# A change to a kernel

A Trainium2 kernel in raw Bass. Each change is traced through the code before it is run; then its result is given, and at the end why.

## The inputs

From the reference program:

~~~python
D_MODEL = 1024
BATCH = 1
SEQ = 2048
DEPTH = 1
CHUNK = 64
Q_BLOCK = 128
D_MIX = D_MODEL
SB_HEAD_DIM = 64
SB_HEADS = (D_MIX // 2) // SB_HEAD_DIM
SB_W = SB_HEADS * SB_HEAD_DIM
MLA_V_DIM = 64
MLA_HEADS = (D_MIX - SB_W) // MLA_V_DIM
MLA_W = MLA_HEADS * MLA_V_DIM
MLA_NOPE_DIM = 64
MLA_ROPE_DIM = 32
MLA_QK_DIM = MLA_NOPE_DIM + MLA_ROPE_DIM
MLA_Q_RANK = (3 * D_MODEL) // 8
MLA_KV_RANK = D_MODEL // 4
ROPE_BASE = 10000.0
IN_SPLITS = (SB_W, SB_W, SB_W, MLA_Q_RANK, MLA_KV_RANK, MLA_ROPE_DIM)
D_IN = sum(IN_SPLITS)
D_FF = 4 * D_MODEL
LN_EPS = 1e-5
RMS_EPS = 1e-6
DEEPNORM_ALPHA = (2.0 * DEPTH) ** 0.25
DEEPNORM_BETA = (8.0 * DEPTH) ** -0.25
N_MOD = 6
kernel_name = "hybrid_sb_mla_deepnorm_adaln_block"
_drawn_inputs = setup_inputs
def setup_inputs(seed: int = 0) -> dict:
    key = jax.random.key(seed)
    ks = jax.random.split(key, 24)
    f32 = jnp.float32
    nrm = lambda k, shape, s: jax.random.normal(k, shape, f32) * s
    L, D = DEPTH, D_MODEL
    x = jax.random.normal(ks[0], (BATCH, SEQ, D), f32)
    c = jax.random.normal(ks[1], (BATCH, D), f32)
    ln_in_g = 1.0 + nrm(ks[2], (D,), 0.02)
    ln_in_b = nrm(ks[3], (D,), 0.02)
    w_ada = nrm(ks[4], (L, D, N_MOD * D), 0.1 * D ** -0.5)
    b_ada = nrm(ks[5], (L, N_MOD * D), 0.02)
    w_in_qk = nrm(ks[6], (L, D, 2 * SB_W), D ** -0.5)
    w_in_v = nrm(ks[7], (L, D, SB_W), D ** -0.5) * DEEPNORM_BETA
    w_in_lat = nrm(ks[8], (L, D, MLA_Q_RANK + MLA_KV_RANK + MLA_ROPE_DIM), D ** -0.5)
    w_in = jnp.concatenate([w_in_qk, w_in_v, w_in_lat], axis=-1)
    q_norm_g = 1.0 + nrm(ks[9], (L, MLA_Q_RANK), 0.02)
    kv_norm_g = 1.0 + nrm(ks[10], (L, MLA_KV_RANK), 0.02)
    w_uq = nrm(ks[11], (L, MLA_Q_RANK, MLA_HEADS * MLA_QK_DIM), MLA_Q_RANK ** -0.5)
    w_uk = nrm(ks[12], (L, MLA_KV_RANK, MLA_HEADS * MLA_NOPE_DIM), MLA_KV_RANK ** -0.5)
    w_uv = nrm(ks[13], (L, MLA_KV_RANK, MLA_HEADS * MLA_V_DIM), MLA_KV_RANK ** -0.5) * DEEPNORM_BETA
    w_ukv = jnp.concatenate([w_uk, w_uv], axis=-1)
    w_o = nrm(ks[14], (L, D_MIX, D), D_MIX ** -0.5) * DEEPNORM_BETA
    ln1_g = 1.0 + nrm(ks[15], (L, D), 0.02)
    ln1_b = nrm(ks[16], (L, D), 0.02)
    w_up = nrm(ks[17], (L, D, D_FF), D ** -0.5)
    w_down = nrm(ks[18], (L, D_FF, D), D_FF ** -0.5) * DEEPNORM_BETA
    ln2_g = 1.0 + nrm(ks[19], (L, D), 0.02)
    ln2_b = nrm(ks[20], (L, D), 0.02)
    return {"x": x, "c": c, "ln_in_g": ln_in_g, "ln_in_b": ln_in_b,
            "w_ada": w_ada, "b_ada": b_ada, "w_in": w_in,
            "q_norm_g": q_norm_g, "kv_norm_g": kv_norm_g, "w_uq": w_uq, "w_ukv": w_ukv,
            "w_o": w_o, "ln1_g": ln1_g, "ln1_b": ln1_b,
            "w_up": w_up, "w_down": w_down, "ln2_g": ln2_g, "ln2_b": ln2_b}
def setup_inputs(seed=0):
    import zlib
    import numpy as np
    out = dict(_drawn_inputs(seed))
    spreads = {}
    factors = {'ln_in_b': 2.769,
     'q_norm_g': 8.0,
     'kv_norm_g': 8.0,
     'w_uq': 3.2,
     'ln1_g': 2.744,
     'ln1_b': 2.737,
     'ln2_g': 2.84,
     'ln2_b': 2.95}
    for name, (base, spread) in spreads.items():
        noise = np.random.default_rng([zlib.crc32(name.encode()), seed]).standard_normal(out[name].shape)
        drawn = base * np.exp(spread * noise) if base else spread * noise
        out[name] = __import__('jax').numpy.asarray(drawn.astype(out[name].dtype))
    for name, factor in factors.items():
        out[name] = (out[name] * factor).astype(out[name].dtype)
    return out
~~~

## The kernel

This version passes the check below. Parts that the changes do not touch are left out, as marked.

~~~python
from contextlib import ExitStack
import concourse.bass as bass
from concourse import mybir
ALU = mybir.AluOpType
ACT = mybir.ActivationFunctionType
F32 = mybir.dt.float32
F32R = mybir.dt.float32r
P = 128
SEQ = 2048
D = 1024
KD = D // P
TG = 512
NG = SEQ // TG
TILES = SEQ // P
HEADS = 8
HD = 64
ROPE = 32
QK = HD + ROPE
SBW = HEADS * HD
Q_RANK = 384
KV_RANK = 256
KQ = Q_RANK // P
KV = KV_RANK // P
D_FF = 4 * D
LN_EPS = 1e-5
RMS_EPS = 1e-6
ALPHA = 2.0 ** 0.25
SB_SCALE = HD ** -0.5
MLA_SCALE = QK ** -0.5
MASKED = -1e30
class Chain:
    def __init__(self, eng, sem, base=0, spare=None):
        self.eng, self.sem, self.base, self.spare, self.n = eng, sem, base, spare, 0
    def stand(self):
        self.eng.sem_inc(self.spare, 1)
    def step(self, instruction):
        self.n += 1
        instruction.then_inc(self.sem, 1)
        self.eng.wait_ge(self.sem, self.base + self.n)
class Scope:
    def __init__(self, nc, phase):
        self.nc, self.phase, self.ctx, self.sems = nc, phase, ExitStack(), []
    def __enter__(self):
        return self
    def __exit__(self, *exc):
        self.ctx.__exit__(*exc)
        if self.sems and exc[0] is None:
            self.nc.clear_and_free_semaphores(self.sems)
            self.nc.all_engine_barrier()
    def sb(self, name, shape, dtype=F32):
        return self.ctx.enter_context(self.nc.sbuf_tensor(f"{self.phase}_{name}", shape, dtype))
    def psum(self, name, shape):
        return self.ctx.enter_context(self.nc.psum_tensor(f"{self.phase}_{name}", shape, F32))
    def sem(self, name):
        self.sems.append(self.nc.alloc_semaphore(f"{self.phase}_{name}"))
        return self.sems[-1]
    def block(self):
        return self.ctx.enter_context(self.nc.Block())
def products(pe, out, wh, wl, xh, xl, first, last):
    pe.matmul(out, wh, xh, start=first, stop=False)
    pe.matmul(out, wl, xh, start=False, stop=False)
    return pe.matmul(out, wh, xl, start=False, stop=last)
def layer_norm_moments(nc, own, x, stats, moments):
    nc.vector.bn_stats(stats[:, 0, :], x[:, 0:512])
    own.step(nc.vector.bn_stats(stats[:, 1, :], x[:, 512:1024]))
    own.stand()
    own.step(nc.vector.bn_aggr(moments, stats[:, :, :].rearrange("p a b -> p (a b)")))
def refine_rsqrt(nc, own, rstd, var, root, tmp):
    own.step(nc.vector.reciprocal(rstd, root))
    own.step(nc.vector.tensor_tensor(tmp, rstd, rstd, ALU.mult))
    own.step(nc.vector.scalar_tensor_tensor(out=tmp, in0=tmp, scalar=-0.5, in1=var, op0=ALU.mult, op1=ALU.mult))
    own.step(nc.vector.scalar_tensor_tensor(out=rstd, in0=tmp, scalar=1.5, in1=rstd, op0=ALU.add, op1=ALU.mult))
def phase_modulation(nc, T, W, R):
    with Scope(nc, "m") as s:
        c_col = s.sb("c_col", [P, KD])
        c_sig = s.sb("c_sig", [P, KD])
        c_act = s.sb("c_act", [P, KD])
        gate = s.sb("gate", [1, 2, D])
# ... lines 79 to 84 stand in the diff
        xg = s.sb("xg", [P, 2, D])
        xn = s.sb("xn", [P, 2, D])
        xt = s.sb("xt", [P, 2, KD, P])
        stats = s.sb("stats", [P, 2, 6])
        moments = s.sb("moments", [P, 4, 2])
        var, root, rstd, tmp = (s.sb(n, [P, 4]) for n in ("var", "root", "rstd", "tmp"))
        ps_row = s.psum("ps_row", [P, D])
        ps_t = s.psum("ps_t", [P, 4, 4, P])
        ps_col = s.psum("ps_col", [P, 512])
        c_loaded, gb_loaded = s.sem("c_loaded"), s.sem("gb_loaded")
        w_loaded = [s.sem(f"w_loaded{i}") for i in range(3)]
# ... lines 96 to 103 stand in the diff
        xn_made = s.sem("xn_made")
        x_turned = s.sem("x_turned")
        x_evacuated = s.sem("x_evacuated")
        gate_stored = s.sem("gate_stored")
# ... lines 108 to 114 stand in the diff
            for n, name in enumerate(("ln_in_g", "ln_in_b")):
                sp.dma_start(gb[:, n, :], T[name].rearrange("(a d) -> a d", a=1).to_broadcast([P, D])).then_inc(gb_loaded, 16)
            with sp.Fori(0, 4) as i:
                for b in range(4):
# ... lines 119 to 126 stand in the diff
            act.sem_inc(x_evacuated, 2)
            for a in range(2):
                act.sem_inc(xt_stored[a], 16)
                act.sem_inc(xn_stored[a], 16)
            act.wait_ge(c_loaded, 16)
            nc.scalar.activation(c_sig[:, :], c_col[:, :], ACT.Sigmoid).then_inc(c_sigmoid, 1)
            with act.Fori(0, 4) as i:
                act.wait_ge(var_made, i + 1)
                nc.scalar.activation(root[:, :], var[:, :], ACT.Sqrt).then_inc(root_made, 1)
                for b in range(4):
                    a = b % 2
                    act.wait_ge(x_turned, i * 4 + b + 3)
                    act.dma_start(W["xn"][bass.ds((i * 4 + b) * P, P), :], xn[:, a, :]).then_inc(xn_stored[a], 16)
                    act.wait_ge(xt_stored[a], i * 32 + (b // 2) * 16 + 16)
                    nc.scalar.activation(xt[:, a, 0:4, :], ps_t[:, 2 * a, :, :], ACT.Copy)
                    nc.scalar.activation(xt[:, a, 4:8, :], ps_t[:, 2 * a + 1, :, :], ACT.Copy).then_inc(x_evacuated, 1)
                    act.wait_ge(x_evacuated, i * 4 + b + 3)
                    act.dma_start(W["xt"].rearrange("(k p) t -> p k t", p=P)[:, :, bass.ds((i * 4 + b) * P, P)], xt[:, a, :, :]).then_inc(xt_stored[a], 16)
            act.wait_ge(mods_taken, 3)
            act.dma_start(W["gate"].rearrange("(a g) d -> a g d", a=1), gate[:, :, :]).then_inc(gate_stored, 16)
            act.wait_ge(gate_stored, 16)
            for a in range(2):
                act.wait_ge(xt_stored[a], 16 + 16 * (TILES // 2))
                act.wait_ge(xn_stored[a], 16 + 16 * (TILES // 2))
        @block.gpsimd
        def _(pool):
            pool.sem_inc(xg_free, 2)
            nc.gpsimd.memset(ones[:, :], 1.0).then_inc(ones_set, 1)
            pool.wait_ge(ones_set, 1)
            nc.gpsimd.affine_select(out=R["ident"][:, :], in_=ones[:, :], compare_op=ALU.is_equal, fill=0.0,
                                    base=0, pattern=[[-1, P]], channel_multiplier=1).then_inc(ident_set, 1)
            nc.gpsimd.affine_select(out=R["ident_r"][:, :], in_=ones[:, :], compare_op=ALU.is_equal, fill=0.0,
                                    base=0, pattern=[[-1, P]], channel_multiplier=1)
            nc.gpsimd.memset(R["zeros"][:, :], 0.0).then_inc(pool_own, 1)
            pool.wait_ge(pool_own, 1)
            nc.gpsimd.affine_select(out=R["strict"][:, :], in_=R["zeros"][:, :], compare_op=ALU.is_gt, fill=MASKED,
                                    base=0, pattern=[[-1, P]], channel_multiplier=1)
            nc.gpsimd.affine_select(out=R["halves"][:, :], in_=R["zeros"][:, 0:64], compare_op=ALU.is_ge, fill=MASKED,
                                    base=-64, pattern=[[0, 64]], channel_multiplier=1)
            pool.wait_ge(gb_loaded, 32)
            with pool.Fori(0, TILES // 2) as i:
                for a in range(2):
                    pool.wait_ge(xg_made, i * 2 + a + 1)
                    pool.wait_ge(xn_stored[a], i * 16 + 16)
                    pool.wait_ge(x_turned, i * 2 + a + 1)
                    nc.gpsimd.tensor_tensor(xn[:, a, :], xg[:, a, :], gb[:, 1, :], ALU.add).then_inc(xn_made, 1)
                    pool.wait_ge(xn_made, i * 2 + a + 1)
                    pool.sem_inc(xg_free, 1)
# ... lines 175 to 185 stand in the diff
                    i = half * 2 + h
                    own = Chain(dve, dve_own, i * OWN + 1, spare)
                    for b in range(4):
                        dve.wait_ge(x_loaded[b], i * 16 + 16)
                        layer_norm_moments(nc, own, x[:, b, :], stats, moments[:, b, :])
                    nc.vector.tensor_scalar(var[:, :], moments[:, :, 1], LN_EPS, None, ALU.add).then_inc(var_made, 1)
                    dve.wait_ge(root_made, i + 1)
                    refine_rsqrt(nc, own, rstd[:, :], var[:, :], root[:, :], tmp[:, :])
                    for b in range(4):
                        own.step(nc.vector.tensor_scalar(xhat[:, :], x[:, b, :], moments[:, b, 0:1], rstd[:, b:b + 1], ALU.subtract, ALU.mult))
                        dve.sem_inc(x_free, 1)
# ... lines 197 to 202 stand in the diff
                nc.vector.tensor_copy(R["shift"][:, bass.ds(half, 1), :], columns[:, 0:1, :])
                nc.vector.tensor_scalar(R["scale"][:, bass.ds(half, 1), :], columns[:, 1:2, :], 1.0, None, ALU.add)
                nc.vector.tensor_scalar(gate[0:1, bass.ds(half, 1), :], ps_row[0:1, :].rearrange("p (a n) -> p a n", a=1), 1.0, None, ALU.add).then_inc(mods_taken, 1)
        @block.tensor
# ... lines 207 to 234 stand in the diff
                        pe.wait_ge(x_evacuated, i * 4 + b + 1)
# ... lines 236 to 241 stand in the diff
    STREAM = len(UNIT_JOB)
    SUM_Q, SUM_KV, V_JOB, Q_JOB, K_JOB, LV_JOB = 9, 12, 16, 20, 28, 32
    STAGED_JOBS = [6, 7, 8, 10, 11, 13, 14, 15] + list(range(16, 36))
    STAGED = len(STAGED_JOBS)
    STAGES = 4
    FIXED = 9
    LAT = KQ + KV
    LATENT_AT, ROTARY_AT = 3 * SBW, 3 * SBW + Q_RANK + KV_RANK
    with Scope(nc, "p") as s:
        xraw = s.sb("xraw", [P, 2, TG])
        hmod = s.sb("hmod", [P, 2, TG])
        hh = s.sb("hh", [P, KD, TG], F32R)
        hl = s.sb("hl", [P, KD, TG], F32R)
        wraw = s.sb("wraw", [P, 2, 1024])
        wh = s.sb("wh", [P, 2, 1024], F32R)
        wl = s.sb("wl", [P, 2, 1024], F32R)
        wvh = s.sb("wvh", [P, KD, SBW], F32R)
        wvl = s.sb("wvl", [P, KD, SBW], F32R)
        wqh = s.sb("wqh", [P, KQ, HEADS, P], F32R)
        wql = s.sb("wql", [P, KQ, HEADS, P], F32R)
        wkh = s.sb("wkh", [P, KV, 1024], F32R)
        wkl = s.sb("wkl", [P, KV, 1024], F32R)
        gains = s.sb("gains", [P, LAT])
        ones = s.sb("ones", [P, P])
        lat = s.sb("lat", [P, LAT, TG])
        lsq = s.sb("lsq", [P, KQ, TG])
        var, root, rstd, tmp = (s.sb(n, [P, TG]) for n in ("var", "root", "rstd", "tmp"))
        lath = s.sb("lath", [P, LAT, TG], F32R)
        latl = s.sb("latl", [P, LAT, TG], F32R)
        table = s.sb("table", [P, SEQ])
        turn = s.sb("turn", [P, 2, TG])
        kr = s.sb("kr", [ROPE, TG])
        stage = s.sb("stage", [P, STAGES, TG])
        seed = s.sb("seed", [1, 16])
        ps = s.psum("ps", [P, BANKS, TG])
        xraw_loaded = [s.sem(f"xraw_loaded{i}") for i in range(2)]
        h_made = s.sem("h_made")
        w_loaded = [s.sem(f"w_loaded{i}") for i in range(2)]
        gains_loaded, table_loaded = s.sem("gains_loaded"), s.sem("table_loaded")
        hh_made, hl_made, wh_made, wl_made, ones_set = (s.sem(n) for n in ("hh_made", "hl_made", "wh_made", "wl_made", "ones_set"))
        job_done = s.sem("job_done")
        bank_free = [s.sem(f"bank_free{i}") for i in range(BANKS)]
        lsq_made, var_made, root_made, latn_made = (s.sem(n) for n in ("lsq_made", "var_made", "root_made", "latn_made"))
        lath_made, latl_made = s.sem("lath_made"), s.sem("latl_made")
        act_staged, dve_staged, kr_made = s.sem("act_staged"), s.sem("dve_staged"), s.sem("kr_made")
        stage_free = s.sem("stage_free")
        kr_free = s.sem("kr_free")
        stored = [s.sem(f"stored{i}") for i in range(2)]
        kr_stored, seed_set = s.sem("kr_stored"), s.sem("seed_set")
        dve_own, spare = s.sem("dve_own"), s.sem("spare")
        block = s.block()
        OWN = 2 * (HEADS + 1) + 4 * 2
        fixed_dmas = [1] * 4 + [3] * 3 + [1] * 2
        unit_dmas = [3 if u == 5 else 1 for u in range(STREAM)]
        def arrived(eng, g, m):
            slot = m % 2
            before = sum(n for j, n in enumerate(fixed_dmas) if j % 2 == slot and j <= m)
            if m >= FIXED:
                per_group = sum(n for u, n in enumerate(unit_dmas) if (FIXED + u) % 2 == slot)
                before += sum(n for u, n in enumerate(unit_dmas) if (FIXED + u) % 2 == slot and u <= m - FIXED)
                eng.wait_ge(w_loaded[slot], g * (16 * per_group) + 16 * before)
            else:
                eng.wait_ge(w_loaded[slot], 16 * before)
        def target(m, high):
            w, v, q, k = (wh, wvh, wqh, wkh) if high else (wl, wvl, wql, wkl)
            if m < 4:
                return v[:, 2 * m:2 * m + 2, :].rearrange("p k n -> p (k n)")
            if m < 7:
                return q[:, m - 4, :, :].rearrange("p h n -> p (h n)")
            if m < FIXED:
                return k[:, m - 7, :]
            return w[:, m % 2, 0:KD * 2 * ROPE] if m - FIXED == 5 else w[:, m % 2, :]
        def raw(m):
            return wraw[:, m % 2, 0:KD * 2 * ROPE] if m - FIXED == 5 else wraw[:, m % 2, :]
        def load_fixed(sp, m):
            done = w_loaded[m % 2]
            if m < 4:
                sp.dma_start(raw(m).rearrange("p (k n) -> p k n", k=2),
                             T["w_in"][0, m * 256:(m + 1) * 256, 2 * SBW:3 * SBW].rearrange("(k p) n -> p k n", p=P)).then_inc(done, 16)
            elif m < 7:
                rows = T["w_uq"][0, (m - 4) * P:(m - 3) * P, :].rearrange("p (h n) -> p h n", n=QK)
                to = raw(m).rearrange("p (h n) -> p h n", n=P)
                sp.dma_start(to[:, :, 0:QK], rows).then_inc(done, 16)
                sp.dma_start(to[:, :, QK:QK + 16], rows[:, :, HD + 16:QK]).then_inc(done, 16)
                sp.dma_start(to[:, :, QK + 16:P], rows[:, :, HD:HD + 16]).then_inc(done, 16)
            else:
                sp.dma_start(raw(m), T["w_ukv"][0, (m - 7) * P:(m - 6) * P, :]).then_inc(done, 16)
        def load_unit(sp, u):
            source = T["w_in"][0].rearrange("(k p) n -> p k n", p=P)
            to = raw(FIXED + u).rearrange("p (k n) -> p k n", k=KD)
            done = w_loaded[(FIXED + u) % 2]
# ... lines 333 to 341 left out
        def _(sp):
            def load_slice(g, k):
                sp.wait_ge(h_made, g * KD + k + 1)
                sp.dma_start(xraw[:, k % 2, :], W["xt"][k * P:(k + 1) * P, bass.ds(g * TG, TG)]).then_inc(xraw_loaded[k % 2], 16)
# ... lines 346 to 356 left out
            sp.dma_start(table[:, :], T["rope"]).then_inc(table_loaded, 16)
            with nc.allow_non_contiguous_dma(reason="five columns of gains"):
                sp.dma_start(gains[:, 0:KQ], T["q_norm_g"][0].rearrange("(k p) -> p k", p=P)).then_inc(gains_loaded, 16)
                sp.dma_start(gains[:, KQ:LAT], T["kv_norm_g"][0].rearrange("(k p) -> p k", p=P)).then_inc(gains_loaded, 16)
# ... lines 361 to 367 left out
        def _(act):
# ... lines 369 to 383 left out
            def to_stage(g, job, rows=P):
# ... lines 385 to 387 left out
                out = nc.scalar.activation(stage[0:rows, n % STAGES, :], ps[0:rows, job % BANKS, :], ACT.Copy)
                if rows == P:
# ... lines 390 to 442 left out
        def _(dve):
# ... lines 444 to 450 left out
            def rotate(own, g, job, lo, out):
                position = bass.ds(g * TG, TG)
                own.step(nc.vector.tensor_tensor(turn[lo:lo + ROPE, 0, :], ps[lo:lo + ROPE, job % BANKS, :], table[lo:lo + ROPE, position], ALU.mult))
                own.step(nc.vector.tensor_tensor(turn[lo:lo + ROPE, 1, :], ps[lo + ROPE:lo + 2 * ROPE, job % BANKS, :], table[lo + ROPE:lo + 2 * ROPE, position], ALU.mult))
                return nc.vector.tensor_tensor(out, turn[lo:lo + ROPE, 0, :], turn[lo:lo + ROPE, 1, :], ALU.add)
            def normalise(own, g, which, first, last, width):
                job = (SUM_Q, SUM_KV)[which]
                dve.wait_ge(job_done, g * JOBS + job + 1)
                nc.vector.tensor_scalar(var[:, :], ps[:, job % BANKS, :], 1.0 / width, RMS_EPS, ALU.mult, ALU.add).then_inc(var_made, 1)
# ... lines 460 to 463 left out
                for j in range(first, last):
                    nc.vector.scalar_tensor_tensor(out=lat[:, j, :], in0=lat[:, j, :], scalar=gains[:, j:j + 1], in1=rstd[:, :],
                                                   op0=ALU.mult, op1=ALU.mult).then_inc(latn_made, 1)
# ... lines 467 to 470 left out
            def group(g, more):
                own = Chain(dve, dve_own, g * OWN)
# ... lines 473 to 503 left out
                assert own.n == OWN
# ... lines 505 to 514 left out
        def _(pool):
            nc.gpsimd.memset(ones[:, :], 1.0).then_inc(ones_set, 1)
# ... lines 517 to 520 left out
            def target_of(g, job):
                tokens = bass.ds(g * TG, TG)
# ... lines 523 to 525 left out
                if job < Q_JOB:
                    return W["v"][bass.ds(g * TG + (job - V_JOB) * P, P), :], P
# ... lines 528 to 531 left out
                return W["lv"][bass.ds(g * TG + (job - LV_JOB) * P, P), :], P
            with pool.Fori(0, NG) as g:
                for n, job in enumerate(STAGED_JOBS):
# ... lines 535 to 538 left out
                    to, rows = target_of(g, job)
                    pool.dma_start(to, stage[0:rows, n % STAGES, :]).then_inc(stored[n % 2], 16)
# ... lines 541 to 544 left out
                    if n == 0:
                        pool.wait_ge(kr_made, g + 1)
                        pool.sem_inc(spare, 1)
                        pool.dma_start(W["lkr"][:, bass.ds(g * TG, TG)], kr[:, :]).then_inc(kr_stored, 16)
# ... lines 549 to 553 left out
        def _(pe):
# ... lines 555 to 557 left out
            def squares_summed(g, job, first, n):
                pe.wait_ge(lsq_made, g * LAT + first + n)
                bank = open_job(g, job)
                for j in range(n):
                    mm = pe.matmul(bank, ones[:, :], lsq[:, j, :], start=(j == 0), stop=(j == n - 1))
                mm.then_inc(job_done, 1)
            pe.wait_ge(ones_set, 1)
            with pe.Fori(0, NG) as g:
# ... lines 566 to 582 left out
                for t in range(4):
                    out = open_job(g, V_JOB + t)
                    rows = slice(t * P, (t + 1) * P)
                    for k in range(KD):
                        mm = products(pe, out, hh[:, k, rows], hl[:, k, rows], wvh[:, k, :], wvl[:, k, :], k == 0, k == KD - 1)
# ... lines 588 to 600 left out
                for t in range(4):
                    out = open_job(g, LV_JOB + t)
                    rows = slice(t * P, (t + 1) * P)
                    for k in range(KV):
                        mm = products(pe, out, lath[:, KQ + k, rows], latl[:, KQ + k, rows], wkh[:, k, 512:1024], wkl[:, k, 512:1024], k == 0, k == KV - 1)
# ... lines 606 to 612 left out
CHUNKS = chunk_base(TILES)
# ... lines 614 to 622 left out
SPLIT_LOW_AT = {k + 2: part for k, part in SPLIT_AT.items()}
# ... lines 624 to 642 left out
class AttentionSide:
# ... lines 644 to 655 left out
        sem = s.sem
# ... lines 657 to 722 left out
    def late_vector(self, dve, y, y_free, H, a, k, begun):
# ... lines 724 to 731 left out
        if sum_:
# ... lines 733 to 735 left out
            nc.vector.tensor_tensor(y[:, :], self.ps_y[0:HD, :], self.y_low[:, :], ALU.add).then_inc(self.y_summed, 1)
    def load_values(self, sp, H, name):
        source = self.W[name].rearrange("(b p) n -> p b n", p=P)
        sp.dma_start(self.v_raw[:, :, :], source[:, :, bass.ds(H * HD, HD)]).then_inc(self.raw_loaded, 16)
    def store(self, sp, y_made, credit, H, group):
        sp.wait_ge(y_made, H * NG + group + 1 + credit)
        sp.dma_start(self.W["yt"][bass.ds(self.row0 + H * HD, HD), group * TG:(group + 1) * TG], self.y[:, :]).then_inc(self.y_stored, 16)
def phase_stick_breaking(nc, T, W, R):
# ... lines 744 to 746 left out
    with Scope(nc, "s") as s:
# ... lines 748 to 759 left out
        keep_made, scanned, ones_set = s.sem("keep_made"), s.sem("scanned"), s.sem("ones_set")
        block = s.block()
        @block.sync
        def _(sp):
            sp.sem_inc(side.y_stored, 16)
            def load(H):
                for half in range(2):
                    sp.dma_start(q_raw[half * HD:(half + 1) * HD, :], W["qk"][bass.ds(H * HD, HD), :]).then_inc(side.raw_loaded, 16)
                    sp.dma_start(k_raw[half * HD:(half + 1) * HD, :], W["qk"][bass.ds(SBW + H * HD, HD), :]).then_inc(side.raw_loaded, 16)
# ... lines 769 to 785 left out
        def _(act):
            def split(H, a, part):
                if part == 0:
                    act.wait_ge(side.raw_loaded, H * 80 + 80)
                to, raw = ((q_stack[a][:, :], q_raw[:, :]), (k_high[a][:, :], k_raw[:, :]), (side.v_halves[a][:, :, 0:HD], side.v_raw[:, :, :]))[part]
# ... lines 791 to 805 left out
            for part in range(3):
                split(0, 0, part)
            over_heads(act, slot)
        @block.vector
        def _(dve):
            def split(H, a, part):
                dve.wait_ge(side.split_high, H * 3 + part + 1)
                low, raw, high = ((q_stack[a][HD:P, :], q_raw[HD:P, :], q_stack[a][HD:P, :]), (k_low[a][:, :], k_raw[:, :], k_high[a][:, :]),
                                  (side.v_halves[a][:, :, HD:P], side.v_raw[:, :, :], side.v_halves[a][:, :, 0:HD]))[part]
# ... lines 815 to 817 left out
            def slot(H, a, k, begun, more):
                side.late_vector(dve, side.y, y_free, H, a, k, begun)
                keep = due(late_chunk(KEEP_LATE), H, a, k, begun)
                if keep:
# ... lines 822 to 832 left out
                    nc.vector.tensor_tensor_scan(later[:, n % SHORT, back], keeps, keeps, start, ALU.mult, ALU.bypass).then_inc(scanned, 1)
                if more and k in SPLIT_LOW_AT:
                    split(H + 1, 1 - a, SPLIT_LOW_AT[k])
            nc.vector.memset(weights[:, :, 512:513], 1.0).then_inc(ones_set, 1)
            dve.wait_ge(ones_set, 1)
            dve.sem_inc(side.low_done, T_BANKS)
            dve.sem_inc(side.y_summed, 1)
            for part in range(3):
                split(0, 0, part)
            over_heads(dve, slot)
        @block.gpsimd
        def _(pool):
            def slot(H, a, k, begun, more):
                if k < CHUNKS:
                    pool.wait_ge(scanned, H * CHUNKS + k + 1)
                    at = side.place(k)
                    nc.gpsimd.tensor_tensor(weights[:, k % RING, at], sig[:, k % SHORT, at], later[:, k % SHORT, at.start + 1:513], ALU.mult).then_inc(weights_made, 1)
# ... lines 850 to 869 left out
def phase_latent_attention(nc, T, W, R):
    EXP_LATE = 4
    RING = 5
    with Scope(nc, "l") as s:
# ... lines 874 to 893 left out
        OWN = CHUNKS + 2 * TILES
        @block.sync
        def _(sp):
            sp.sem_inc(side.y_stored, 16)
            def load(H):
                lq = W["lq"].rearrange("h r t -> (h r) t")
                sp.dma_start(q_raw[:, :], lq[bass.ds(H * QK, QK), :]).then_inc(side.raw_loaded, 16)
                sp.dma_start(k_raw[0:HD, :], W["lk"][bass.ds(H * HD, HD), :]).then_inc(side.raw_loaded, 16)
                sp.dma_start(k_raw[HD:QK, :], W["lkr"]).then_inc(side.raw_loaded, 16)
                side.load_values(sp, H, "lv")
            def turn_inverses(H, group):
                sp.wait_ge(inverse_made, H * TILES + 4 * group + 4)
                rows = W["inverse"][bass.ds(H, 1), group * TG:(group + 1) * TG]
                sp.dma_start(rows.rearrange("a (b p) -> p (a b)", p=P), inverse[:, 4 * group:4 * group + 4], allow_slow_non_contiguous=True).then_inc(inverse_stored, 16)
                sp.wait_ge(inverse_stored, H * (16 * NG) + group * 16 + 16)
                sp.dma_start(inverse_rows[:, group % 2, :], rows.to_broadcast([HD, TG])).then_inc(inverse_loaded[group % 2], 16)
# ... lines 910 to 932 left out
        def _(act):
            def split(H, a, part):
                if part == 0:
                    act.wait_ge(side.raw_loaded, H * 64 + 64)
                to, raw = ((q_high[a][:, :], q_raw[:, :]), (k_high[a][:, :], k_raw[:, :]), (side.v_halves[a][:, :, 0:HD], side.v_raw[:, :, :]))[part]
# ... lines 938 to 951 left out
            for part in range(3):
                split(0, 0, part)
            over_heads(act, slot)
        @block.vector
        def _(dve):
            def own_count(H, qb):
                return H * OWN + chunk_base(qb) + 2 * qb
# ... lines 959 to 961 left out
            def slot(H, a, k, begun, more):
                if k < CHUNKS:
# ... lines 964 to 969 left out
                    if j == length - 1:
# ... lines 971 to 973 left out
                        nc.vector.tensor_scalar(bias[:, qb:qb + 1], row_max[:, :], -MLA_SCALE, None, ALU.mult).then_inc(bias_made, 1)
# ... lines 975 to 990 left out
        def _(pool):
            def split(H, a, part):
                pool.wait_ge(side.split_high, H * 3 + part + 1)
                low, raw, high = ((q_low[a][:, :], q_raw[:, :], q_high[a][:, :]), (k_low[a][:, :], k_raw[:, :], k_high[a][:, :]),
                                  (side.v_halves[a][:, :, HD:P], side.v_raw[:, :, :], side.v_halves[a][:, :, 0:HD]))[part]
                nc.gpsimd.tensor_tensor(low, raw, high.bitcast(F32), ALU.subtract).then_inc(side.split_low, 1)
            def slot(H, a, k, begun, more):
                sum_ = due(Y_AT.get, H, a, k, begun)
                if sum_:
# ... lines 1000 to 1003 left out
                    nc.gpsimd.tensor_tensor(side.y[:, :], y_sum[:, :], inverse_rows[:, group % 2, :], ALU.mult).then_inc(y_made, 1)
# ... lines 1005 to 1007 left out
            for part in range(3):
                split(0, 0, part)
            over_heads(pool, slot)
        @block.tensor
        def _(pe):
            def slot(H, a, k, begun, more):
                if k == 0:
                    pe.wait_ge(side.split_low, H * 3 + 2)
                if k < CHUNKS:
                    qb, j, cols = side.table[k]
                    rows = slice(qb * P, (qb + 1) * P)
# ... lines 1019 to 1022 left out
                    mm = products(pe, out, q_high[a][:, rows], q_low[a][:, rows], k_high[a][:, cols], k_low[a][:, cols], True, not diagonal)
# ... lines 1024 to 1029 left out
def load_rows(sp, s_loaded, W, T, gates, gate, gain, bias):
    sp.dma_start(gates[:, 0, :], W["gate"][gate:gate + 1, :].to_broadcast([P, D])).then_inc(s_loaded, 16)
    sp.dma_start(gates[:, 1, :], T[gain].to_broadcast([P, D])).then_inc(s_loaded, 16)
    sp.dma_start(gates[:, 2, :], T[bias].to_broadcast([P, D])).then_inc(s_loaded, 16)
def phase_output_projection(nc, T, W, R):
    PAIRS = TILES // 2
    PIECES = 4
    with Scope(nc, "o") as s:
# ... lines 1038 to 1043 left out
        rows = s.sb("rows", [P, 3, D])
# ... lines 1045 to 1056 left out
        w_loaded = [s.sem(f"w_loaded{i}") for i in range(2)]
# ... lines 1058 to 1072 left out
        OWN = 2 * 1 + 2 * 2 + 4 + 2 * 2
        @block.sync
        def _(sp):
            def load_tile(i, a):
                tokens = bass.ds((i * 2 + a) * P, P)
# ... lines 1078 to 1081 left out
            for m in range(PIECES):
                if m >= 2:
                    sp.wait_ge(wl_made, m - 1)
                sp.dma_start(wraw[:, m % 2, :, :], T["w_o"][0, m * 256:(m + 1) * 256, :].rearrange("(k p) n -> p k n", p=P)).then_inc(w_loaded[m % 2], 16)
# ... lines 1086 to 1088 left out
            load_rows(sp, rows_loaded, W, T, rows, 0, "ln1_g", "ln1_b")
# ... lines 1090 to 1093 left out
        def _(act):
# ... lines 1095 to 1100 left out
            def late(i):
                for a in range(2):
                    act.wait_ge(x1_turned, i * 2 + a + 1)
                    act.dma_start(W["x1"][bass.ds((i * 2 + a) * P, P), :], x1[:, a, :]).then_inc(x1_stored[a], 16)
# ... lines 1105 to 1109 left out
                    act.dma_start(W["h2t"].rearrange("(k p) t -> p k t", p=P)[:, :, bass.ds((i * 2 + a) * P, P)], h2[:, a, :, :]).then_inc(h2_stored[a], 16)
# ... lines 1111 to 1121 left out
            for m in range(PIECES):
                act.wait_ge(w_loaded[m % 2], 16 * (m // 2 + 1))
# ... lines 1124 to 1135 left out
        def _(dve):
# ... lines 1137 to 1142 left out
            def pair(i, more):
                own = Chain(dve, dve_own, i * OWN, spare)
                for a in range(2):
                    dve.wait_ge(mixed, i * 2 + a + 1)
                    nc.vector.tensor_tensor(z[:, a, :], ps[:, a, :], rows[:, 0, :], ALU.mult).then_inc(gated, 1)
# ... lines 1148 to 1151 left out
                    own.step(nc.vector.scalar_tensor_tensor(out=z[:, a, :], in0=xn[:, a, :], scalar=ALPHA, in1=z[:, a, :], op0=ALU.mult, op1=ALU.add))
                    dve.sem_inc(summed, 1)
                    layer_norm_moments(nc, own, z[:, a, :], stats, moments[:, a, :])
                nc.vector.tensor_scalar(var[:, :], moments[:, :, 1], LN_EPS, None, ALU.add).then_inc(var_made, 1)
                dve.wait_ge(root_made, i + 1)
                refine_rsqrt(nc, own, rstd[:, :], var[:, :], root[:, :], tmp[:, :])
                for a in range(2):
                    own.step(nc.vector.tensor_scalar(xhat[:, :], z[:, a, :], moments[:, a, 0:1], rstd[:, a:a + 1], ALU.subtract, ALU.mult))
                    dve.wait_ge(xg_free, i * 2 + a + 1)
                    own.step(nc.vector.tensor_tensor(xg[:, a, :], xhat[:, :], rows[:, 1, :], ALU.mult))
                    dve.sem_inc(xg_made, 1)
                assert own.n == OWN
# ... lines 1164 to 1174 left out
        def _(pool):
            pool.sem_inc(xg_free, 2)
            pool.wait_ge(rows_loaded, 48)
            with pool.Fori(0, PAIRS) as i:
                for a in range(2):
                    pool.wait_ge(xg_made, i * 2 + a + 1)
                    pool.wait_ge(x1_free, i * 2 + a + 1)
                    nc.gpsimd.tensor_tensor(x1[:, a, :], xg[:, a, :], rows[:, 2, :], ALU.add).then_inc(x1_made, 1)
# ... lines 1183 to 1209 left out
def phase_mlp(nc, T, W, R):
    ROUNDS = D_FF // 512
    H_SLOTS = 4
    with Scope(nc, "f") as s:
        rows = s.sb("rows", [P, 3, D])
# ... lines 1215 to 1254 left out
        def _(sp):
            sp.sem_inc(y_stored, 64)
            def load_round(g, j):
                for a in range(2):
                    sp.wait_ge(upl_made, g * (2 * ROUNDS) + j * 2 + a + 1)
                    sp.dma_start(up_raw[:, a, :, :], T["w_up"][0].rearrange("(k p) n -> p k n", p=P)[:, :, bass.ds(j * 512 + a * 256, 256)]).then_inc(up_loaded[a], 16)
                for a in range(2):
                    sp.wait_ge(downl_made, g * (2 * ROUNDS) + j * 2 + a + 1)
                    sp.dma_start(down_raw[:, a, :, :], T["w_down"][0, bass.ds(j * 512 + a * 256, 256), :].rearrange("(k p) n -> p k n", p=P)).then_inc(down_loaded[a], 16)
            def store(g):
                for t in range(4):
                    sp.wait_ge(y_made, g * 4 + t + 1)
                    sp.dma_start(W["out"][bass.ds(g * TG + t * P, P), :], z[:, t, :]).then_inc(y_stored, 16)
            def group(g, begun):
                for k in range(KD):
                    sp.wait_ge(hl_made, g * KD + k + 1)
                    sp.dma_start(hraw[:, k % H_SLOTS, :], W["h2t"][k * P:(k + 1) * P, bass.ds(g * TG, TG)]).then_inc(h_loaded[k % H_SLOTS], 16)
# ... lines 1272 to 1275 left out
                else:
                    load_rows(sp, rows_loaded, W, T, rows, 1, "ln2_g", "ln2_b")
# ... lines 1278 to 1280 left out
                sp.dma_start(z[:, :, :], W["x1"][bass.ds(g * TG, TG), :].rearrange("(t p) n -> p t n", p=P)).then_inc(z_loaded, 16)
# ... lines 1282 to 1326 left out
        def _(pool):
# ... lines 1328 to 1335 left out
            def add_bias(g):
                for t in range(4):
                    pool.wait_ge(xg_made, g * 4 + t + 1)
                    nc.gpsimd.tensor_tensor(z[:, t, :], z[:, t, :], rows[:, 2, :], ALU.add).then_inc(y_made, 1)
# ... lines 1340 to 1359 left out
        def _(dve):
            def take_moments(g):
                own = Chain(dve, dve_own, g * (OWN_MOMENTS + OWN_NORM), spare)
                dve.wait_ge(z_loaded, g * 16 + 16)
                for t in range(4):
                    dve.wait_ge(added, (g + 1) * (4 * ROUNDS) + t - 1)
                    own.step(nc.vector.tensor_tensor(total[:, t, :], total[:, t, :], rows[:, 0, :], ALU.mult))
                    own.step(nc.vector.scalar_tensor_tensor(out=z[:, t, :], in0=z[:, t, :], scalar=ALPHA, in1=total[:, t, :], op0=ALU.mult, op1=ALU.add))
                    layer_norm_moments(nc, own, z[:, t, :], stats, moments[:, t, :])
                nc.vector.tensor_scalar(var[:, :], moments[:, :, 1], LN_EPS, None, ALU.add).then_inc(var_made, 1)
                assert own.n == OWN_MOMENTS
            def normalise(g):
# ... lines 1372 to 1374 left out
                for t in range(4):
                    own.step(nc.vector.tensor_scalar(z[:, t, :], z[:, t, :], moments[:, t, 0:1], rstd[:, t:t + 1], ALU.subtract, ALU.mult))
                    nc.vector.tensor_tensor(z[:, t, :], z[:, t, :], rows[:, 1, :], ALU.mult).then_inc(xg_made, 1)
                assert own.n == OWN_NORM
            def round_(g, j, first):
# ... lines 1380 to 1383 left out
                for t in range(4):
# ... lines 1385 to 1387 left out
                    else:
                        dve.wait_ge(added, n * 4 + 2)
                        nc.vector.tensor_tensor(total[:, t, :], ps_d[:, t % 2, :], total[:, t, :], ALU.add).then_inc(added, 1)
# ... lines 1391 to 1436 left out
def build(nc, T, out):
    W = {
        "xn": nc.dram_tensor("xn_scratch", (SEQ, D), F32).ap(),
        "xt": nc.dram_tensor("xt_scratch", (D, SEQ), F32).ap(),
        "qk": nc.dram_tensor("qk_scratch", (2 * SBW, SEQ), F32).ap(),
        "v": nc.dram_tensor("v_scratch", (SEQ, SBW), F32).ap(),
        "lq": nc.dram_tensor("lq_scratch", (HEADS, QK, SEQ), F32).ap(),
        "lk": nc.dram_tensor("lk_scratch", (HEADS * HD, SEQ), F32).ap(),
        "lkr": nc.dram_tensor("lkr_scratch", (ROPE, SEQ), F32).ap(),
        "lv": nc.dram_tensor("lv_scratch", (SEQ, HEADS * HD), F32).ap(),
        "yt": nc.dram_tensor("yt_scratch", (D, SEQ), F32).ap(),
        "inverse": nc.dram_tensor("inverse_scratch", (HEADS, SEQ), F32).ap(),
        "x1": nc.dram_tensor("x1_scratch", (SEQ, D), F32).ap(),
        "h2t": nc.dram_tensor("h2t_scratch", (D, SEQ), F32).ap(),
        "gate": nc.dram_tensor("gate_scratch", (2, D), F32).ap(),
        "seed": nc.dram_tensor("seed_scratch", (1, 16), F32).ap(),
    }
    W["out"] = out[0]
    with Scope(nc, "r") as s:
# ... lines 1456 to 1460 left out
        for phase in PHASES:
            phase(nc, T, W, R)
# ... lines 1463 to 1473 left out
_INS = ['x', 'c', 'ln_in_g', 'ln_in_b', 'w_ada', 'b_ada', 'w_in', 'q_norm_g', 'kv_norm_g', 'w_uq', 'w_ukv', 'w_o',
        'ln1_g', 'ln1_b', 'w_up', 'w_down', 'ln2_g', 'ln2_b']
_OUTS = [((1, 2048, 1024), 'float32')]
def _rope_table():
# ... lines 1478 to 1480 left out
    cos, sin = _np.cos(ang).T.astype(_np.float32), _np.sin(ang).T.astype(_np.float32)
    half = _np.concatenate([cos, cos, -sin, sin], axis=0)
    return _np.ascontiguousarray(_np.concatenate([half, half], axis=0))
def kernel(**inputs):
# ... lines 1485 to 1489 left out
    arrays, T = {}, {}
    for name in _INS:
        a = _np.ascontiguousarray(inputs[name])
        arrays[f"in_{name}_dram"] = a
        T[name] = nc.dram_tensor(f"in_{name}_dram", a.shape, _mybir.dt.from_np(a.dtype), kind="ExternalInput").ap()
    arrays["rope_dram"] = _rope_table()
    T["rope"] = nc.dram_tensor("rope_dram", (128, 2048), F32, kind="ExternalInput").ap()
    (shape, dtype), = _OUTS
    out = nc.dram_tensor("out_0_dram", shape, _mybir.dt.from_np(_np.dtype(dtype)), kind="ExternalOutput").ap()
    build(nc, T, out)
    r = _run(nc, [arrays], core_ids=[0])
    return r.results[0]["out_0_dram"]
~~~

## The check

Each version is built for the chip and then run in the instruction-level simulator with its race detector on. The run must end, and the outputs must be finite and agree with the reference within bounds. A version can fail by a data race, a semaphore race, a deadlock, NaN or inf, wrong values, a read of memory that it has not written, or a refusal by the build. The simulator fills memory that was never written with NaN and refuses most reads of bytes that still belong to an earlier tile. The race detector takes semaphore waits and drains, with what follows from them, as order. Queue order serves between TensorE's matmuls and transposes, except in the row-tile case below; on another engine it does not order a compute instruction's write after an earlier compute instruction's read, whatever the distance. It also counts as data races, when nothing orders them, two engines on one PSUM bank and 32-partition quadrant, reads included; two matmuls from different row tiles of one tiling mode into one bank and quadrant; and two Pool instructions in which different Q7 cores both read or both write the same 16 partitions, the cores being counted from each operand's start partition. A wait on an engine's compute instruction covers its earlier compute instructions. Most reads of SBUF or PSUM bytes last written under another tensor's name are refused, padding included.

## Change 1, to the kernel above

~~~diff
--- before.py
+++ after.py
@@ -79,6 +79,7 @@
         ones = s.sb("ones", [P, P])
         w = s.sb("w", [P, 3, KD, 512])
         b_row = s.sb("b_row", [1, 3, 512])
+        partial = s.sb("partial", [P, 3, 512])
         gb = s.sb("gb", [P, 2, D])
         x = s.sb("x", [P, 4, D])
         xhat = s.sb("xhat", [P, D])
@@ -96,8 +97,8 @@
         x_loaded = [s.sem(f"x_loaded{i}") for i in range(4)]
         xn_stored = [s.sem(f"xn_stored{i}") for i in range(2)]
         xt_stored = [s.sem(f"xt_stored{i}") for i in range(2)]
-        ones_set, ident_set, c_sigmoid, c_ready = s.sem("ones_set"), s.sem("ident_set"), s.sem("c_sigmoid"), s.sem("c_ready")
-        mod_summed = s.sem("mod_summed")
+        ones_set, ident_set, c_sigmoid = s.sem("ones_set"), s.sem("ident_set"), s.sem("c_sigmoid")
+        partial_made, mod_summed = s.sem("partial_made"), s.sem("mod_summed")
         mods_taken = s.sem("mods_taken")
         x_free = s.sem("x_free")
         xg_made, xg_free = s.sem("xg_made"), s.sem("xg_free")
@@ -108,7 +109,7 @@
         var_made, root_made = s.sem("var_made"), s.sem("root_made")
         dve_own, pool_own, spare = s.sem("dve_own"), s.sem("pool_own"), s.sem("spare")
         block = s.block()
-        OWN = 4 * 2 + 4 + 4 * 2
+        OWN = 4 * 2 + 4 + 4 * 2 + 3 * (KD - 1)
         @block.sync
         def _(sp):
             sp.dma_start(c_col[:, :], T["c"].rearrange("a (p k) -> (a p) k", k=KD)).then_inc(c_loaded, 16)
@@ -119,8 +120,9 @@
                     sp.wait_ge(x_free, i * 4 + b + 1)
                     sp.dma_start(x[:, b, :], T["x"][0, bass.ds((i * 4 + b) * P, P), :]).then_inc(x_loaded[b], 16)
                 for a in range(3):
+                    sp.wait_ge(partial_made, i * 3 + a + 1)
+                    sp.dma_start(w[:, a, :, :], T["w_ada"][0].rearrange("(p k) n -> p k n", k=KD)[:, :, bass.ds((i * 3 + a) * 512, 512)]).then_inc(w_loaded[a], 16)
                     sp.wait_ge(mod_summed, i * 3 + a + 1)
-                    sp.dma_start(w[:, a, :, :], T["w_ada"][0].rearrange("(p k) n -> p k n", k=KD)[:, :, bass.ds((i * 3 + a) * 512, 512)]).then_inc(w_loaded[a], 16)
                     sp.dma_start(b_row[:, a, :], T["b_ada"][:, bass.ds((i * 3 + a) * 512, 512)]).then_inc(w_loaded[a], 16)
         @block.scalar
         def _(act):
@@ -175,11 +177,11 @@
         @block.vector
         def _(dve):
             dve.sem_inc(mods_taken, 1)
+            dve.sem_inc(partial_made, 3)
             dve.sem_inc(x_free, 4)
             dve.wait_ge(c_sigmoid, 1)
             own = Chain(dve, dve_own)
             own.step(nc.vector.tensor_tensor(c_act[:, :], c_col[:, :], c_sig[:, :], ALU.mult))
-            dve.sem_inc(c_ready, 1)
             dve.wait_ge(gb_loaded, 32)
             with dve.Fori(0, 2) as half:
                 for h in range(2):
@@ -197,6 +199,16 @@
                         dve.wait_ge(xg_free, i * 4 + b + 1)
                         own.step(nc.vector.tensor_tensor(xg[:, b % 2, :], xhat[:, :], gb[:, 0, :], ALU.mult))
                         dve.sem_inc(xg_made, 1)
+                    for a in range(3):
+                        dve.wait_ge(w_loaded[a], i * 32 + 32)
+                        dve.wait_ge(mod_summed, i * 3 + a + 1)
+                        part = partial[:, a, :]
+                        own.step(nc.vector.tensor_scalar(part, w[:, a, 0, :], c_act[:, 0:1], None, ALU.mult))
+                        for k in range(1, KD):
+                            add = nc.vector.scalar_tensor_tensor(out=part, in0=w[:, a, k, :], scalar=c_act[:, k:k + 1], in1=part, op0=ALU.mult, op1=ALU.add)
+                            if k < KD - 1:
+                                own.step(add)
+                        add.then_inc(partial_made, 1)
                     assert own.n == OWN
                 dve.wait_ge(mod_summed, half * 6 + 9)
                 columns = ps_col[:, 0:2 * KD].rearrange("p (v k) -> p v k", v=2)
@@ -207,28 +219,22 @@
         def _(pe):
             pe.sem_inc(x_turned, 2)
             pe.sem_inc(mod_summed, 3)
-            pe.wait_ge(c_ready, 1)
             pe.wait_ge(ident_set, 1)
             def chunk(c, a):
                 if c < 4:
                     for t in range(4):
                         out, rows = ps_col[:, 4 * c + t:4 * c + t + 1], slice(t * P, (t + 1) * P)
-                        for k in range(KD):
-                            pe.matmul(out, w[:, a, k, rows], c_act[:, k:k + 1], start=(k == 0), stop=False)
+                        pe.matmul(out, partial[:, a, rows], ones[:, 0:1], start=True, stop=False)
                         mm = pe.matmul(out, b_row[0:1, a, rows], ones[0:1, 0:1], start=False, stop=True)
                 else:
                     out = ps_row[0:1, (c - 4) * 512:(c - 3) * 512]
-                    for k in range(KD):
-                        pe.matmul(out, c_act[:, k:k + 1], w[:, a, k, :], start=(k == 0), stop=False)
+                    pe.matmul(out, ones[:, 0:1], partial[:, a, :], start=True, stop=False)
                     mm = pe.matmul(out, ones[0:1, 0:1], b_row[0:1, a, :], start=False, stop=True)
                 return mm
             with pe.Fori(0, 2) as half:
                 pe.wait_ge(mods_taken, half + 1)
                 for h in range(2):
                     i = half * 2 + h
-                    for a in range(3):
-                        pe.wait_ge(w_loaded[a], i * 32 + 32)
-                        chunk(h * 3 + a, a).then_inc(mod_summed, 1)
                     for b in range(4):
                         a = b % 2
                         pe.wait_ge(xn_made, i * 4 + b + 1)
@@ -236,6 +242,10 @@
                         for k in range(KD):
                             mm = pe.transpose(ps_t[:, 2 * a + k // 4, k % 4, :], xn[:, a, k * P:(k + 1) * P], R["ident"][:, :])
                         mm.then_inc(x_turned, 1)
+                    for a in range(3):
+                        pe.wait_ge(w_loaded[a], i * 32 + 32)
+                        pe.wait_ge(partial_made, i * 3 + a + 4)
+                        chunk(h * 3 + a, a).then_inc(mod_summed, 1)
 def phase_projection(nc, T, W, R):
     JOBS, BANKS = 36, 6
     UNIT_JOB = [0, 1, 2, 3, 4, 5, 6, 7, 8, 10, 11, 13, 14, 15]
~~~

### Trace

1. The diff, hunk by hunk.
 - SBUF: `partial` [P, 3, 512] fp32 is added, 6 KiB per partition.
 - Semaphores: `c_ready` goes and `partial_made` comes.
 - `OWN` gains `3 * (KD - 1)`.
 - SP: the `w` load waits on `partial_made`; the `b_row` load still waits on `mod_summed`. Both increment `w_loaded[a]`.
 - DVE: `partial_made` gets 3 at the start, `c_ready` goes, and a loop over `a` makes `partial[:, a, :]` from `w` and `c_act`.
 - PE: the `c_ready` wait goes. `chunk` becomes one matmul with `partial` and `ones`, plus the bias matmul.
 - PE: the chunks move after the four transposes and gain a `partial_made` wait.

2. Space. Growth is 6 KiB. The printed large buffers of this phase are w 48, x 16, gb, gate, xg, xn and xt 8 each, b_row and partial 6 each, and xhat 4 KiB, about 120 KiB. The `R` tensors are left out, but this is far from the roughly 208 KiB usable.

3. Does `own.n == OWN` hold? The constant is 8 + 4 + 8 + 21 = 41. Moments give 4 × 2 = 8, the refinement 4, and the `xhat`/`xg` steps 8. Each `a` gives one `tensor_scalar` step plus k = 1..6, that is 7, and three give 21. The sum is 41. The base `i * OWN + 1` includes the step that made `c_act`: trip 0 covers 2..42, trip 1 starts from 42, and trip 3 ends at 165. The counts agree.

4. Is each DVE read inside the new loop ordered?
 - `c_act` was written by a stepped instruction before the loop and is never rewritten.
 - `part` is written by the stepped `tensor_scalar`. Each add through k = 6 is stepped, so k = 7 reads landed data. That matters because the Trainium skill's VectorE page says the DRAIN does not make a same-engine read after write safe.
 - The k = 7 add carries `partial_made`. The next DVE instruction writes another slot `a` and does not read this one.
 - In-place use names the same elements in `out` and `in1`.
 - Both tensor inputs and the [P, 1] scalar start at partition 0 in SBUF, so the two-quadrant hang cannot arise. The operands are legal.

5. Can `w` be overwritten while DVE reads it? SP for trip 1, a = 0 waits `partial_made >= 4`. The first 3 come from `dve.sem_inc(partial_made, 3)` and the fourth from the k = 7 add of trip 0, a = 0. The k = 0..6 reads were stepped before it. Trip 2, a = 1 waits 8 = 3 + 5, the fifth partial, which is trip 1, a = 1. Trip 3, a = 2 waits 12 = 3 + 9, trip 2, a = 2. PE no longer reads `w`. The slot is free each time.

6. `partial` reuse: DVE waits `mod_summed >= i * 3 + a + 1`. Trip 0 meets 1..3 from PE's initial 3. Trip 1, a = 0 needs 4, the bias matmul ending chunk (0, 0), which follows the matmul that read `partial`. In the other direction PE waits `partial_made >= i * 3 + a + 4`: 4 for the first and 15 for the last, with 3 + 12 = 15 increments in all. Each number names exactly one producer.

7. Does the split of the two loads make `w_loaded[a]` ambiguous? `w`(1) may now be in flight while PE has not yet passed its `w_loaded[a] >= 32` for trip 0. Could `w`(1) stand in for a missing `b_row`(0)? DVE waits `w_loaded[a], i * 32 + 32` before making the partial, and `w`(1) is issued only after that partial. Thus both trip-0 transfers have fully landed, the value is 32, and `w`(1) raises it only after that. At 48 PE's wait is already satisfied for the right reason. For trip 1, 64 needs both `w`(1) and `b_row`(1), since no third transfer can be issued before DVE passes 64. The increments that meet each wait are fixed by this order.

8. `b_row` reuse: its load for trip 1 waits `mod_summed >= 4 + a`, after the bias matmul read it. Its landing is covered by PE's `w_loaded` wait of step 7.

9. With `c_ready` gone, who orders `ones` for PE? Pool does `memset(ones)`, waits `ones_set`, then issues the `ident` select with `ident_set`. PE waits `ident_set >= 1`, which therefore follows the memset. PE no longer touches `c_act`.

10. Is there a wait cycle from moving the chunks?
 - Trip 0: SP loads x, then `w` and `b_row` on initial credits. DVE runs moments, then four tiles. At b = 2 `xg_free >= 3` needs Pool's first add, whose `x_turned >= 1` holds from the initial 2.
 - Pool's adds 2 and 3 need `x_turned` 3 and 4, from PE's transposes 0 and 1, which now run before the chunks and need `xn_made` 1 and 2 and initial `x_evacuated` credit.
 - DVE then makes the partials from `w`; PE finishes its transposes and does the chunks.
 - Trip 1: SP issues the x loads on `x_free` 5..8, given in trip 0's tile loop, before it blocks on `w`. DVE partials wait `mod_summed` 4..6 from PE's trip-0 chunks, which need only trip-0 partials.
 - End of half 0: DVE waits `mod_summed >= 9` = 3 + 6, which PE reaches after trip 1. It then raises `mods_taken` to 2, which PE awaits at the top of half 1.
 - Trip 3 ends with `mod_summed` 15 = 6 + 9 and `mods_taken` 3, which ACT awaits. No circle remains.

11. PSUM: could DVE read `ps_col` or `ps_row` while PE writes? PE's first chunk of half 1 follows `mods_taken >= 2`, whose increment is on the last of DVE's three reads. Transposes use `ps_t`, 4 banks; `ps_row` has 2 and `ps_col` 1, so 7 of 8 banks. Within a column group, `start=True` clears the bank's bits and sets those of its own column, and the bias matmul then adds. Other columns are already closed, and clearing bits keeps data. The K = 128 then K = 1 pairing into one bank is the sequence the old chunk ended with, in queue order.

12. Values: the old result was sum over p, k of c_act[p, k] · w[p, k, n]. DVE now sums over k in fp32, and the ones column sums over p. In `c < 4`, `partial[:, a, rows].T @ ones` gives a [128, 1] column; otherwise `ones.T @ partial` gives [1, 512]. Shapes match `out`, and only rounding changes.

13. Weighing: no fault is met. The riskiest new access is SP's early refill of `w` beside PE's later wait on the shared `w_loaded[a]`; `dve.wait_ge(w_loaded[a], i * 32 + 32)` ahead of `partial_made` closes it. Some doubt stays over how strictly the detector judges that unordered later increment. The forecast is a pass.

Verdict before the run: it passes the check (chance of passing: 83 in 100).

### Result

The version passed the check.

## Why change 1 passed

A near version failed with a semaphore race:

~~~text
SemaphoreRace: DVE (I-20658) waits for semaphore $102 m_w_loaded0 >= 16, which can be met by SP (I-111) (incremented it to 16) and also by SP (I-113) (incremented it to 32): on hardware the wait may pass after either.
~~~

From that version to this one:

~~~diff
--- before.py
+++ after.py
@@ -201,5 +201,5 @@
                         dve.sem_inc(xg_made, 1)
                     for a in range(3):
-                        dve.wait_ge(w_loaded[a], i * 32 + 16)
+                        dve.wait_ge(w_loaded[a], i * 32 + 32)
                         dve.wait_ge(mod_summed, i * 3 + a + 1)
                         part = partial[:, a, :]
~~~

The place most easily broken is the new DVE wait on `w_loaded[a]`. Two SP transfers per trip, `w[:, a, :, :]` and `b_row[:, a, :]`, both end in `.then_inc(w_loaded[a], 16)`. DVE reads only `w`, so 16 per trip looks enough.

The near version waited `i * 32 + 16`, and the message says the wait of 16 can be met by SP (I-111) and by SP (I-113). These are likely the `w` and `b_row` loads of slot 0; the message names neither. A count of 16 does not say which transfer landed. The deciding rule is in the message, and the Trainium skill's DMA page agrees: completion is not FIFO per issuing engine, and two DMAs in flight on one semaphore can satisfy a count before the wanted one has landed. On a chip DVE could thus read part of `w` too early (not run).

The passing line, `dve.wait_ge(w_loaded[a], i * 32 + 32)`, demands both transfers. The next `w` load sits behind `sp.wait_ge(partial_made, i * 3 + a + 1)`, and that partial is made only after DVE's wait, so no third transfer can supply the count. PE's later wait for the same 32 is met by those same two transfers.

The trace in hindsight. The forecast was right, and step 7 decided it: both trip-0 transfers must land before DVE passes 32, and `w` for trip 1 is issued only after that. Recounted: `OWN` is 41, the last chain value 165, `partial_made` and `mod_summed` both end at 15, and PSUM takes 7 banks. One sentence of step 4 is too broad, with no effect on the verdict: after `a = 2` the next DVE instruction is a `bn_stats` or the copy to `R["shift"]`, which does not write another slot of `partial`, though it does not read this one either. Step 13's doubt about the later increment beside PE's wait is settled for the simulator by the pass. Step 2's total omits the `R` tensors, and step 12's rounding claim had no computed bound; the run accepted both.

To carry over. When a change gives a second engine its own wait on a semaphore shared by two DMAs, check that the count requires every transfer that may be in flight together with the one it needs, even if that engine reads only one of the buffers, and that any later transfer is issued only after the wait passes or after the transfers it counts have landed.
